# A change to a kernel

A Trainium2 kernel in raw Bass. Each change is traced through the code before it is run; then its result is given, and at the end why.

## The inputs

From the reference program:

~~~python
D_MODEL = 2048
BATCH = 1
SEQ = 256
DEPTH = 1
MEM_LEN = 256
EPS = 1e-6
NEG_INF = -1e30
ROPE_THETA = 500000.0
Q_BLOCK = 128
DA_HEADS = 8
DA_DK = 64
DA_DV = 2 * DA_DK
NSA_HEADS = 16
NSA_GROUPS = 4
NSA_HPG = NSA_HEADS // NSA_GROUPS
NSA_DK = 64
CMP_LEN = 32
CMP_STRIDE = 16
CMP_HIDDEN = 128
SEL_LEN = 64
SEL_TOPK = 16
WINDOW = 512
FORCE_BONUS = 100.0
ROPE_DIM = DA_DK // 4
X_HEADS = 4
X_DH = 128
PEER_HEADS = 8
PEER_NKEYS = 128
PEER_EXPERTS = PEER_NKEYS * PEER_NKEYS
PEER_DQ = 256
PEER_TOPK = 16
PEER_CHUNK = 128
SPLIT_SIZES = (DA_HEADS * 2 * DA_DK, DA_HEADS * 2 * DA_DK, DA_HEADS * DA_DV,
               NSA_HEADS * NSA_DK, 6 * NSA_GROUPS * NSA_DK, NSA_HEADS * 3, 2 * D_MODEL)
IN_COLS = sum(SPLIT_SIZES)
SPLIT_POINTS = [int(o) for o in np.cumsum(SPLIT_SIZES)[:-1]]
kernel_name = 'hybrid_diffattn_nsa_peer_block'
~~~

The reference program's inputs, by name, type and shape:

~~~text
x: float32 [1, 256, 2048]
mem: float32 [1, 256, 2048]
positions: int32 [1, 256]
norm_mix_g: float32 [1, 2048]
w_in: float32 [1, 2048, 9776]
da_lambda_q1: float32 [1, 64]
da_lambda_k1: float32 [1, 64]
da_lambda_q2: float32 [1, 64]
da_lambda_k2: float32 [1, 64]
da_subln_g: float32 [1, 128]
nsa_cmp_pos: float32 [1, 32, 64]
nsa_cmpk_w1: float32 [1, 2048, 128]
nsa_cmpk_w2: float32 [1, 128, 64]
nsa_cmpv_w1: float32 [1, 2048, 128]
nsa_cmpv_w2: float32 [1, 128, 64]
w_branch_da: float32 [1, 1024, 2048]
w_branch_nsa: float32 [1, 1024, 2048]
w_out: float32 [1, 2048, 2048]
norm_x_g: float32 [1, 2048]
norm_mem_g: float32 [1, 2048]
w_xq: float32 [1, 2048, 512]
w_xkv: float32 [1, 2048, 1024]
w_xo: float32 [1, 512, 2048]
norm_ffn_g: float32 [1, 2048]
peer_wq: float32 [1, 2048, 2048]
peer_keys1: float32 [1, 128, 128]
peer_keys2: float32 [1, 128, 128]
peer_u: float32 [1, 16384, 2048]
peer_v: float32 [1, 16384, 2048]
norm_final_g: float32 [2048]
~~~

## The kernel

This version passes the check below. Parts that the changes do not touch are left out, as marked.

~~~python
import math
from contextlib import ExitStack
import numpy as np
import concourse.bass as bass
from concourse import mybir
F32 = mybir.dt.float32
U32 = mybir.dt.uint32
I32 = mybir.dt.int32
F32R = mybir.dt.float32r
ALU = mybir.AluOpType
ACT = mybir.ActivationFunctionType
AX = mybir.AxisListType
P = 128
D = 2048
S = 256
C = S // P
KT = D // P
NW = 512
PIECES = 8
KS = KT // PIECES
# ... lines 21 to 29 left out
NG_COLS = N_H * 3
# ... lines 31 to 38 left out
X_H, X_DH = 4, 128
X_SCALE = X_DH ** -0.5
PH, PK, NKEYS = 8, 16, 128
UNITS = PH * C
HW = 2 * NKEYS
HK = KS * NW // HW
HP = PIECES // 2
T_KV, T_QKV, T_NG, T_BG, T_BR, T_WO, T_XQ, T_XO, T_PQ = 0, 2, 13, 14, 22, 26, 30, 31, 32
N_TILES = 36
N_QKV, N_BG, N_BR, N_WO, N_PQ = 11, 8, 4, 4, 4
A_PQ = T_XO
H_MEM, H_X, H_OT, H_MIX, H_X2, H_OX, H_X3 = 0, 8, 16, 24, 32, 40, 42
# ... lines 51 to 59 stand in the diff
LAG = 2
# ... lines 61 to 66 stand in the diff
def raw_slot(g):
    if g < 2 * HP:
        return 11 + g
    return g if g < 11 else (g - 11) % 8
# ... lines 71 to 84 left out
        self.eng, self.sem, self.n, self.var, self.per = eng, sem, 0, None, 0
# ... lines 86 to 95 left out
def block_program(nc, x, mem, positions, norm_mix_g, w_in, lq1, lk1, lq2, lk2, subln_g, cmp_pos, ck1, ck2,
# ... lines 97 to 99 left out
    with ctx:
        def sb(name, shape, dt=F32):
            return ctx.enter_context(nc.sbuf_tensor(name, shape, dt))
        def sem(name):
            return ctx.enter_context(nc.semaphore(name))
# ... lines 105 to 127 left out
        xn3 = xn3_t[:, :, :]
# ... lines 129 to 143 left out
        later = big[:, 4 * D:4 * D + 6144]
        xf = big[:, 7 * D:9 * D].rearrange("p (k s) -> p k s", k=KT)
# ... lines 146 to 156 left out
        kT = arena[:, 1024:1280]
        Sc, Pr, at = ([m[:, f:f + 1024].rearrange("p (b n) -> p b n", b=2) for m in (arena, later)] for f in (1536, 2560, 3584))
        dqk = arena[:, 4608:5120].rearrange("p (c t n) -> p c t n", c=C, t=2)
# ... lines 160 to 165 stand in the diff
        raw_pieces = [wq[:, s, :, :] for s in range(8)] + [later[:, f:f + KS * NW].rearrange("p (k n) -> p k n", k=KS) for f in (2048, 3072, 5120)] + [wb[:, s, :, :] for s in range(8)]
        scores = later[:, 0:UNITS * 256]
        qpT = later[:, 4096:5120].rearrange("p (j s) -> p j s", j=4)
        half_mix = big[:, 2048:2560]
        vmem = sb("vmem", [P, C, NW])
        kxT = sb("kxT", [P, X_H, S])
# ... lines 172 to 198 left out
        sums = sb("sums", [P, 6, 4])
        rec = sb("rec", [P, 8])
# ... lines 201 to 209 left out
        kxT_flat = kxT[:, :, :].rearrange("p h s -> p (h s)")
        wk = vmem_flat[:, 0:256].rearrange("p (t n) -> p t n", t=2)
        wk2 = vmem_flat[:, 256:512]
        top = sb("top", [P, 2, PK])
        topi = sb("topi", [P, 2, PK], U32)
        topf = sb("topf", [P, 2, PK])
        cand = vmem_flat[:, 512:768].rearrange("p (a b) -> p a b", a=PK)
        sc16 = sb("sc16", [P, PK])
        ci = sb("ci", [P, PK], U32)
# ... lines 219 to 234 left out
        B = [psum[:, n * NW:(n + 1) * NW] for n in range(8)]
# ... lines 236 to 251 left out
        tp_ready = [sem(f"tp_ready{b}") for b in range(2)]
        tp_free = [sem(f"tp_free{b}") for b in range(2)]
        consts_ready, sq_done, ms_done, rstd_done, xn_done = map(sem, ("consts_ready", "sq_done", "ms_done", "rstd_done", "xn_done"))
        dve_steps, act_steps, pool_steps = map(sem, ("dve_steps", "act_steps", "pool_steps"))
        angle_ready, sin_done, rope_done = map(sem, ("angle_ready", "sin_done", "rope_done"))
        lam_in, lam_exp = sem("lam_in"), sem("lam_exp")
        cmp_staged, blk_ready, hid_ready, hid_done, cmp_ready, cmp_done = map(sem, ("cmp_staged", "blk_ready", "hid_ready", "hid_done", "cmp_ready", "cmp_done"))
        staged, sc_ready, sc_free, nm_ready, exp_done = map(sem, ("staged", "sc_ready", "sc_free", "nm_ready", "exp_done"))
        da_ready, pt_ready, at_ready, pv_ready, ev_done = map(sem, ("da_ready", "pt_ready", "at_ready", "pv_ready", "ev_done"))
        dT_ready, dT_free, nqT_ready, nqT_free, kT_ready, kT_free, cs_ready, cs_free, pcT_ready, pcT_free = map(sem, (
            "dT_ready", "dT_free", "nqT_ready", "nqT_free", "kT_ready", "kT_free", "cs_ready", "cs_free", "pcT_ready", "pcT_free"))
        cm_ready, cexp_done, cp_ready = map(sem, ("cm_ready", "cexp_done", "cp_ready"))
        subln_sq, subln_ms, subln_rstd, subln_done, mix_ready, h_done = map(sem, ("subln_sq", "subln_ms", "subln_rstd", "subln_done", "mix_ready", "h_done"))
        idx_ready, idx_v_ready = map(sem, ("idx_ready", "idx_v_ready"))
        pool_turns, pe_turns, dve_turns = map(sem, ("pool_turns", "pe_turns", "dve_turns"))
        u_landed = [sem(f"u_landed{r}") for r in range(RING)]
        v_landed = [sem(f"v_landed{r}") for r in range(RING)]
        dot_done, v_used, route_scores, route_exp, gelu_done, ga_ready, diag_ready, vacc_free, y_done = map(
# ... lines 270 to 276 stand in the diff
        def last_slot(j):
            return (v_ring, u_ring)[j % 2][:, j % (2 * RING) // 2, :]
        def last_landed(eng, j):
            r, turn = j % (2 * RING) // 2, j // (2 * RING) + 1
# ... lines 281 to 288 left out
        def head_wide(piece):
            return piece.rearrange("p k n -> p (k n)").rearrange("p (k n) -> p k n", k=HK)
# ... lines 291 to 296 left out
        def _(sp):
# ... lines 298 to 350 left out
            def raw_piece(g):
                s = raw_slot(g)
                if g < 2 * HP:
                    src = pq_heads[g % HP][:, :, g // HP * HW:(g // HP + 1) * HW]
                    dst = head_wide(raw_pieces[s])
                else:
                    tile, n = 1 + (g - 2 * HP) // PIECES, g % PIECES
                    src = pq[n][:, :, tile * NW:(tile + 1) * NW]
                    dst = raw_pieces[s]
                sp.dma_start(dst, src).then_inc(wq_landed[s], 16)
            for n in range(PIECES):
                load(n, T_XQ, xq[n])
            sp.wait_ge(w_used, T_XQ * PIECES + WR)
            for g in range(HP):
                raw_piece(g)
            for i in range(WR):
                sp.wait_ge(w_split, T_XQ * PIECES + WR + i + 1 + WR)
                xo_piece(i)
            for i in range(WR, PIECES):
                sp.wait_ge(w_used, T_XQ * PIECES + WR + (i - WR) // 2 + 1 + WR)
                xo_piece(i)
            sp.wait_ge(w_used, T_XO * PIECES + WR)
            sp.dma_start(grow, norm_ffn_g[0].partition_broadcast(P)).then_inc(grow_landed, 16)
            for g in range(HP, 2 * HP):
                raw_piece(g)
# ... lines 376 to 383 stand in the diff
                    sp.wait_ge(xo_done, X_H + (g - 11) // 2 + 1)
                else:
                    sp.wait_ge(wq_used, g - 7)
                raw_piece(g)
            sp.wait_ge(wq_used, RAWS)
            sp.dma_start(gfin[:, :], norm_final_g.partition_broadcast(P)).then_inc(gfin_landed, 16)
            sp.wait_ge(y_done, 1)
            last_landed(sp, PK - 2)
            sp.dma_start(out_v[:, 0, :], xn3[:, 0, :]).then_inc(out_landed, 16)
            for n in range(2):
                for q, ready, count in ((n, y_act, n + 1), (n + 2, y_done, n + 2)):
                    sp.wait_ge(ready, count)
                    sp.dma_start(out_v[:, 1, q * NW:(q + 1) * NW], xn3[:, 1, q * NW:(q + 1) * NW]).then_inc(out_landed, 16)
            sp.wait_ge(out_landed, 16 * 5)
        @block.gpsimd
        def _(pool):
# ... lines 400 to 463 left out
            def fetch_u(u, j, par):
                r = j % RING
                pool.wait_ge(dot_done, u * 16 + (j + 1))
                if not isinstance(u, int):
                    pool.sem_inc(pool_turns, 1)
                nc.gpsimd.indirect_dma_start(u_ring[:, r, :], None, peer_u[0],
                                             bass.IndirectOffsetOnAxis(ap=idx_u[par][:, j:j + 1], axis=0)).then_inc(u_landed[r], 16)
# ... lines 471 to 482 left out
            def fetch_last(j):
# ... lines 484 to 490 left out
                nc.gpsimd.indirect_dma_start(last_slot(j), None, peer_v[0],
                                             bass.IndirectOffsetOnAxis(ap=idx_v[1][:, j:j + 1], axis=0)
                                             ).then_inc((v_landed, u_landed)[j % 2][k % RING], 16)
            def both_rows(u, par, more=True):
                for j in range(PK):
# ... lines 496 to 501 left out
                    else:
                        if j + U_LEAD == PK:
                            pool.wait_ge(v_used, UNITS * 16 + (RING - 32))
# ... lines 505 to 507 left out
            def step(u, par, more=True):
                pool.wait_ge(v_used, u * 16 + (RING - 32))
                pool.sem_inc(pool_turns, 1)
                keep_indices(u - 1, 1 - par)
                both_rows(u, par, more)
            pool.wait_ge(idx_first, 1)
# ... lines 514 to 539 stand in the diff
                if j % 2 == 0:
                    if ahead == PK:
                        pool.wait_ge(idx_ready, 4)
                    fetch_u(2 + ahead // PK, ahead % PK, ahead // PK)
                    ahead += 1
# ... lines 545 to 557 left out
        def _(pe):
            def tp_begin(n):
                pe.wait_ge(tp_free[n % 2], n // 2 + 1)
                return B[2 + n % 2]
            def evacuated(n):
                pe.wait_ge(tp_free[n % 2], n // 2 + 2)
# ... lines 564 to 568 left out
            def transposes(n, tiles):
                bank = tp_begin(n)
                pe.sem_inc(pe_turns, 1)
                transpose_all(bank, tiles).then_inc(tp_ready[n % 2], 1)
            def part(tile, acc, n, lhs, bank=0, first=0, final=PIECES - 1, cols=NW):
                pe.wait_ge(w_split, tile * PIECES + (n + 1 + WR))
                for c in range(C):
                    if n == first:
                        pe.wait_ge((acc_free if bank == 0 else nacc_free)[c], acc + 1)
                    for k in range(KS):
                        hi, lo = (lhs[:, t, (n - first) * KS + k, c * P:(c + 1) * P] for t in range(2))
                        w_h, w_l = (ws[:, n % WR, t, k, 0:cols] for t in range(2))
                        dst = B[bank + c][:, 0:cols]
# ... lines 582 to 632 left out
            for n in range(PIECES):
# ... lines 634 to 636 left out
                for k in range(KS):
                    kk = n * KS + k
                    w_h, w_l = (ws[:, n % WR, t, k, 0:NG_COLS] for t in range(2))
                    dst = B[0][0:NG_COLS, 0:S]
# ... lines 641 to 684 left out
            with pe.Fori(0, N_G) as g:
                for j in range(2):
                    step = g * 2 + j
                    U = [g * 12 + (6 * j + u) for u in range(6)]
# ... lines 689 to 831 left out
            def qx_transposes(c):
                pe.wait_ge(act_steps, 5 + 2 * c)
# ... lines 834 to 845 left out
            def XS(v):
                c, hp = v // 2, v % 2
                for m in range(2):
                    last = nc.tensor.matmul(B[X_BANKS[v]][:, m * S:(m + 1) * S], qxT[:, 2 * hp + m, c * P:(c + 1) * P],
                                            kxT[:, 2 * hp + m, :], start=True, stop=True)
                last.then_inc(sc_ready, 1)
# ... lines 852 to 880 stand in the diff
                                            start=(k == 0), stop=(k == X_H - 1))
                    if k == X_H - 1:
# ... lines 883 to 893 stand in the diff
                    kk = n * HK + k
                    last = nc.tensor.matmul(B[c][:, 0:HW], xf[:, kk, c * P:(c + 1) * P], head_wide(raw_pieces[raw_slot(n)])[:, k, :],
                                            start=(kk == 0), stop=(kk == KT - 1))
                if c == 1:
                    last.then_inc(wq_used, 1)
                elif n == HP - 1:
                    last.then_inc(acc0_ready, 1)
            def h0_transposes(c):
                pe.wait_ge(act_steps, 8 + c)
                transposes(G_H0T[c], [(stage_b[:, c, t * P:(t + 1) * P], t * P) for t in range(2)])
            def h0_scores(c):
                evacuated(G_H0T[c])
                bank = tp_begin(G_H0S[c])
# ... lines 907 to 924 stand in the diff
            def h1_scores():
                evacuated(G_H1T)
                bank = tp_begin(G_H1S)
                for c in range(C):
                    for half in range(2):
                        last = nc.tensor.matmul(bank[:, (2 * c + half) * P:(2 * c + half + 1) * P],
                                                qpT[:, 2 + half, c * P:(c + 1) * P], keysT[:, half, :],
                                                start=True, stop=True)
                last.then_inc(tp_ready[1], 1)
            def raw_tile_piece(i, n):
                g = 2 * HP + (i - 1) * PIECES + n
                pe.wait_ge(wq_landed[raw_slot(g)], 16 * raw_turn(g))
                if n == 0 and i == 1:
                    pe.wait_ge(act_steps, 9)
                for c in range(C):
                    if n == 0 and i > 1:
                        pe.wait_ge(acc_free[c], i + A_PQ + 1)
                    for k in range(KS):
                        last = nc.tensor.matmul(B[c], xf[:, n * KS + k, c * P:(c + 1) * P], raw_pieces[raw_slot(g)][:, k, :],
                                                start=(n == 0 and k == 0), stop=(n == PIECES - 1 and k == KS - 1))
                    if c == C - 1:
                        last.then_inc(wq_used, 1)
                    elif n == PIECES - 1:
                        last.then_inc(acc0_ready, 1)
# ... lines 949 to 954 left out
            def tile_scores(i):
                for c in range(C):
                    pe.wait_ge(tp_free[c], i * 2 + GQ // 2 + 2)
                for hh in range(2):
# ... lines 959 to 963 left out
                    last.then_inc(tp_ready[hh], 1)
            def v_slot(u, c, j, first=False, final=False):
                r = j % RING
                pe.wait_ge(v_landed[r], u * 64 + 16 * (j // RING + 1))
# ... lines 968 to 976 left out
            pe.wait_ge(sc_free, 48 + LAG)
            for c in range(C):
                pe.wait_ge(nacc_free[c], 1 + N_BR)
# ... lines 980 to 1024 stand in the diff
            for i in range(1, N_PQ):
                for n in range(2 if i == 1 else 0, PIECES):
                    raw_tile_piece(i, n)
# ... lines 1028 to 1038 left out
            for c in range(C):
                pe.wait_ge(acc_free[c], A_PQ + N_PQ + 1)
                pe.wait_ge(tp_free[c], (GQ + 14) // 2 + 2)
# ... lines 1042 to 1054 left out
        def _(act):
            A = nc.scalar.activation
# ... lines 1057 to 1083 left out
            def four(n):
                return B[2 + n % 2].rearrange("p (t s) -> p t s", t=4)
# ... lines 1086 to 1097 left out
            def evac(n, dst, src):
                act.wait_ge(tp_ready[n % 2], n // 2 + 1)
                A(dst, src, ACT.Copy).then_inc(tp_free[n % 2], 1)
# ... lines 1101 to 1172 left out
            def x_exps(v):
                act.wait_ge(nm_ready, 48 + v + 1)
                act.wait_ge(pt_ready, 48 + v + 1)
                for m in range(2):
                    last = A(Pr[1][:, v % 2, m * S:(m + 1) * S], B[X_BANKS[v]][:, m * S:(m + 1) * S], ACT.Exp,
                             scale=X_SCALE, bias=x_nmx[:, v, m:m + 1], accum_out=sums[:, v, 1 + m:2 + m])
                last.then_inc(exp_done, 1)
            def copy_pt(U, u, nt, x=0):
                act.wait_ge(pt_ready, U + 1 + LAG)
                act.wait_ge(pv_ready, U + 1)
                A(at[x][:, u % 2, 0:nt * P], B[6][:, 0:nt * P], ACT.Copy).then_inc(at_ready, 1)
            with act.Fori(0, N_G) as g:
                for j in range(2):
                    step = g * 2 + j
                    U = [g * 12 + (6 * j + u) for u in range(6)]
# ... lines 1188 to 1266 left out
            def x_query(c):
                copy_acc(c, T_XQ, T_XQ, stage_b[:, c, :], 2)
                act.wait_ge(acc_free[c], T_XQ + 2)
                act.sem_inc(act_steps, 2)
# ... lines 1271 to 1279 stand in the diff
                A(stage_b[:, c, :], h[:, c, q * NW:(q + 1) * NW], ACT.Square, accum_out=h_ssq[:, c, q:q + 1]).then_inc(h_sq, 1)
                act.wait_ge(h_sq, 4 * c + q + 1)
            x_query(0)
            x_query_T(0)
            x_exps(0), x_exps(1)
            x_query(1)
# ... lines 1286 to 1302 stand in the diff
                        act.wait_ge(acc0_ready, i + (A_PQ + 1))
                    else:
                        act.wait_ge(wq_used, i * PIECES + 2 * HP)
                    A(stage_b[:, c, :], B[c], ACT.Copy, scale=rstd[:, 6 + c:7 + c]).then_inc(acc_free[c], 1)
                    act.wait_ge(acc_free[c], i + (A_PQ + 2))
                    act.sem_inc(act_steps, 1)
                for c in range(C):
                    act.wait_ge(tp_ready[c], i * 2 + (GQ // 2 + 1))
                    A(qpT[:, :, c * P:(c + 1) * P], four(c), ACT.Copy).then_inc(tp_free[c], 1)
                for hh in range(2):
                    act.wait_ge(tp_ready[hh], i * 2 + (GQ // 2 + 2))
                    A(scores[:, bass.ds(i * 1024 + 512 * hh, 512)] if not isinstance(i, int) else scores[:, i * 1024 + 512 * hh:i * 1024 + 512 * hh + 512],
                      B[2 + hh], ACT.Copy).then_inc(tp_free[hh], 1)
            def route_softmax(u):
                act.wait_ge(route_scores, u + 1)
                A(ex[:, :], sc16[:, :], ACT.Exp, bias=nsc[:, :], accum_out=exs[:, 0:1]).then_inc(route_exp, 1)
            def h0_query(c):
                if c == 0:
                    act.wait_ge(acc0_ready, A_PQ + 1)
                else:
                    act.wait_ge(wq_used, HP)
# ... lines 1324 to 1341 stand in the diff
            for c in range(C):
                act.wait_ge(acc_free[c], A_PQ + 2)
            act.sem_inc(act_steps, 1)
            evac(G_H1T, qpT[:, 2:4, :], B[2].rearrange("p (t s) -> p t s", t=2))
            evac(G_H1S, scores[:, 2 * HW:4 * HW], B[3])
            route_softmax(1)
            query_tile(1)
            def gelu(par, u):
                act.wait_ge(dot_done, u * 16 + (16 + RING))
                A(act_u[:, :], dots[:, par, :], ACT.Gelu, scale=rstd[:, 6 + par:7 + par]).then_inc(gelu_done, 1)
            def diagonals(par, u, js):
                for j in js:
# ... lines 1354 to 1361 stand in the diff
            gelu(1, 1)
            diagonals(0, 0, range(RING, 12))
            route_softmax(3)
# ... lines 1365 to 1379 left out
            def last_diagonals(ps):
                for p in ps:
                    act.wait_ge(v_used, (UNITS - 1) * 16 + (p + 1))
                    A(diag[:, p % RING, :], ident[:, :], ACT.Copy, scale=ga[:, 1, 2 * p:2 * p + 1]).then_inc(diag_ready, 1)
# ... lines 1384 to 1396 left out
        def _(dve):
# ... lines 1398 to 1562 left out
            with dve.Fori(0, N_G) as g:
                link.loop(g, ATT_STEPS)
                for j in range(2):
                    step = g * 2 + j
                    U = [g * 12 + (6 * j + u) for u in range(6)]
# ... lines 1568 to 1704 left out
            def XEV(v):
                c, hp, bank = v // 2, v % 2, B[5 if v == 1 else 7]
                dve.wait_ge(pv_ready, 48 + v + 1 + LAG)
                link(V.reciprocal(rec[:, 2 * v:2 * v + 2], sums[:, v, 1:3]))
                V.tensor_tensor(ox[:, c, 256 * hp:256 * hp + 256].rearrange("p (m d) -> p m d", m=2), bank[:, 0:256].rearrange("p (m d) -> p m d", m=2),
                                rec[:, 2 * v:2 * v + 2].unsqueeze(2).broadcast_to([P, 2, P]), ALU.mult).then_inc(ev_done, 1)
# ... lines 1711 to 1717 stand in the diff
                V.tensor_scalar(x_nmx[:, v, :], x_max[:, v, :], -X_SCALE, None, ALU.mult).then_inc(nm_ready, 1)
            def xo_out(p):
# ... lines 1720 to 1726 stand in the diff
            def mean_h(c):
                dve.wait_ge(h_sq, 4 * c + 3)
                link(V.reduce_sum(h_msq[:, c, 0:1], h_ssq[:, c, 0:3], axis=AX.X))
                link(V.tensor_scalar(h_msq[:, c, 1:2], h_msq[:, c, 0:1], 1.0 / D, EPS, ALU.mult, ALU.add))
                dve.wait_ge(h_sq, 4 * c + 4)
                V.scalar_tensor_tensor(out=msq[:, 6 + c:7 + c], in0=h_ssq[:, c, 3:4], scalar=1.0 / D, in1=h_msq[:, c, 1:2],
                                       op0=ALU.mult, op1=ALU.add).then_inc(ms_done, 1)
            def best8(src, vals, ids):
                dve.sem_inc(dve_turns, 1)
                link(V.max(vals[:, 0:8], src))
                dve.sem_inc(dve_turns, 1)
            def next8(src, scratch, vals, ids):
                link(V.match_replace(scratch, vals[:, 0:8], src, -3.0e38))
                dve.sem_inc(dve_turns, 1)
# ... lines 1741 to 1748 stand in the diff
                link(last)
                dve.sem_inc(dve_turns, 1)
                for src, scratch, vals, ids in halves:
                    V.max_index(ids[:, 0:8], vals[:, 0:8], src)
                for src, scratch, vals, ids in halves:
                    last = V.match_replace(scratch, vals[:, 0:8], src, -3.0e38)
                link(last)
                dve.sem_inc(dve_turns, 1)
                for src, scratch, vals, ids in halves:
                    last = V.max(vals[:, 8:16], scratch)
                link(last)
                dve.sem_inc(dve_turns, 1)
                for src, scratch, vals, ids in halves:
# ... lines 1762 to 1770 stand in the diff
                link(V.tensor_scalar(ab[:, 1, cols], ci[:, cols], PK - 1, None, ALU.bitwise_and))
                link(V.tensor_copy(abf[:, :, cols], ab[:, :, cols]))
                for t in range(2):
                    last = V.tensor_tensor(onehot[:, t, cols, :], abf[:, t, cols].unsqueeze(2).broadcast_to([P, n, PK]),
                                           iota16[:, :].unsqueeze(1).broadcast_to([P, n, PK]), ALU.is_equal)
# ... lines 1776 to 1788 left out
                V.scalar_tensor_tensor(out=idx_u[par][:, cols], in0=e12[:, 0, cols], scalar=float(NKEYS), in1=e12[:, 1, cols],
                                       op0=ALU.mult, op1=ALU.add).then_inc(ready, 1)
# ... lines 1791 to 1815 stand in the diff
                dve.wait_ge(route_exp, u + 1)
                link(V.reciprocal(exs[:, 1:2], exs[:, 0:1]))
                link(V.tensor_scalar(gw[:, par, :], ex[:, :], exs[:, 1:2], None, ALU.mult))
            XMX(0), XMX(1)
# ... lines 1820 to 1836 stand in the diff
                dve.wait_ge(dot_done, u * 16 + (j + RING))
                V.scalar_tensor_tensor(out=product, in0=u_ring[:, r, :], scalar=1.0, in1=xn3[:, par, :], op0=ALU.mult, op1=ALU.mult,
# ... lines 1839 to 1842 left out
                    dve.wait_ge(diag_ready, u * 16 - 16)
                V.tensor_tensor(ga[:, par, :], act_u[:, :], gw[:, par, :], ALU.mult).then_inc(ga_ready, 1)
# ... lines 1845 to 1854 stand in the diff
                if j == 12:
                    route_weights(1, 1)
            def step(u, par, route_next, weigh_last=True):
                for j in range(PK):
                    dot(u, par, j)
                    if route_next and j == 3:
                        route_keys(scores[:, bass.ds(u * 256 + 256, 256)] if not isinstance(u, int) else scores[:, u * 256 + 256:u * 256 + 512])
                    if route_next and j == 5:
# ... lines 1863 to 1869 stand in the diff
            dve.wait_ge(tp_free[1], G_H1S // 2 + 2)
            step(1, 1, True, False)
            step(2, 0, True, False)
            weigh(2, 0)
            for hh in range(2):
                dve.wait_ge(tp_free[hh], (GQ + 14) // 2 + 2)
# ... lines 1876 to 1954 left out
~~~

## The check

Each version is built for the chip and then run in the instruction-level simulator with its race detector on. The run must end, and the outputs must be finite and agree with the reference within bounds. A version can fail by a data race, a semaphore race, a deadlock, NaN or inf, wrong values, a read of memory that it has not written, or a refusal by the build. The simulator fills memory that was never written with NaN and refuses most reads of bytes that still belong to an earlier tile.

## Change 1, to the kernel above

~~~diff
--- before.py
+++ after.py
@@ -51,9 +51,9 @@
 N_MEM, N_X, N_X2, N_X3 = 0, 8, 16, 24
 G_MEM, G_POS, G_KEYS, G_MK, G_X, G_CMP, G_NG, G_ATT = 0, 8, 9, 10, 12, 20, 24, 26
 G_OT = G_ATT
-G_MIX, G_X2, G_QX, G_OX, G_X3 = (G_OT + n for n in (8, 16, 24, 26, 28))
-G_H0T, G_H0S = (G_X3 + 4, G_X3 + 10), (G_X3 + 5, G_X3 + 11)
-G_H1T, G_H1S = G_X3 + 12, G_X3 + 13
+G_MIX, G_X2, G_QX = (G_OT + n for n in (8, 16, 24))
+G_OX, G_X3, G_H0T, G_H0S = ((G_QX + n, G_QX + m) for n, m in ((2, 9), (3, 10), (7, 14), (8, 15)))
+G_H1T, G_H1S = G_QX + 16, G_QX + 17
 GQ = G_H1S + 1 - 4
 T_CMP = T_QKV + K_CMP // NW
 ATT_STEPS, ROUTE_STEPS = 56, 17
@@ -61,6 +61,7 @@
 RING = 4
 S_BANK = (4, 2)
 X_BANKS = (4, 5, 0, 1)
+XO_BANK = (4, 5, 4, 5, 6, 7, 1, 0)
 U_LEAD = 4
 QR = 19
 RAWS = 2 * HP + (N_PQ - 1) * PIECES
@@ -160,6 +161,7 @@
         nqs = arena[:, 5120:5632].rearrange("p (c t k d) -> p c t k d", c=C, t=2, k=2)
         kks = arena[:, 1280:1536].rearrange("p (c k d) -> p c k d", c=C, k=2)
         pcT = arena[0:N_CMP, 5632:6144].rearrange("p (t s) -> p t s", t=2)
+        x_at = [later[:, f:f + 512] for f in (3584, 2048)]
         qxT = later[:, 0:1024].rearrange("p (h s) -> p h s", h=X_H)
         oxT = later[:, 1024:2048].rearrange("p (h s) -> p h s", h=X_H)
         ox = later[:, 4608:5632].rearrange("p (c n) -> p c n", c=C)
@@ -270,7 +272,7 @@
             sem, ("dot_done", "v_used", "route_scores", "route_exp", "gelu_done", "ga_ready", "diag_ready", "vacc_free", "y_done"))
         wq_landed = [sem(f"wq_landed{r}") for r in range(QR)]
         wq_used = sem("wq_used")
-        xo_done, xo_free, h_sq, idx_first = sem("xo_done"), sem("xo_free"), sem("h_sq"), sem("idx_first")
+        xo_done, xo_free, h_sq, idx_first, rec_ready = map(sem, ("xo_done", "xo_free", "h_sq", "idx_first", "rec_ready"))
         h_last = sem("h_last")
         y_act, pre_done = sem("y_act"), sem("pre_done")
         v_added, last_sq, last_ms, last_rstd = map(sem, ("v_added", "last_sq", "last_ms", "last_rstd"))
@@ -376,8 +378,8 @@
             sp.wait_ge(ev_done, 48 + X_H + 1)
             for g in range(2 * HP, 2 * HP + 2):
                 raw_piece(g)
-            for b in range(2):
-                sp.wait_ge(tp_ready[b], (G_OX + b) // 2 + 1)
+            for n in G_OX:
+                sp.wait_ge(tp_ready[n % 2], n // 2 + 1)
             raw_piece(2 * HP + 2)
             for g in range(11, RAWS):
                 if g < 19:
@@ -514,26 +516,28 @@
             for j in range(RING):
                 fetch_u(0, j, 0)
             rsqrt(3, 1)
+            for j in range(RING, 8):
+                fetch_u(0, j, 0)
             pool.wait_ge(idx_ready, 1)
             keep_indices(0, 0)
-            for j in range(RING, 10):
+            for j in range(8, 12):
                 fetch_u(0, j, 0)
             pool.wait_ge(wq_used, 2 * HP)
             for j in range(RING):
                 fetch_v(0, j, 0)
-            for j in range(10, PK):
+            for j in range(12, PK):
                 fetch_u(0, j, 0)
             pool.wait_ge(idx_ready, 2)
             keep_indices(1, 1)
             for j in range(PK):
                 fetch_u(1, j, 1)
             pool.wait_ge(idx_ready, 3)
-            for j in range(U_LEAD):
+            for j in range(2 * RING):
                 fetch_u(2, j, 0)
-            ahead = U_LEAD
+            ahead = 2 * RING
             for j in range(RING, PK):
                 fetch_v(0, j, 0)
-                if (j - RING) % 3 != 2:
+                if j % 3 == 0:
                     fetch_u(2, ahead, 0)
                     ahead += 1
             for j in range(PK):
@@ -852,29 +856,33 @@
             def XT(v):
                 probs_T(48 + v, v, 4, exp_done, 48 + v + 1 + LAG, 1)
             def XV(v):
-                hp, a, bank = v % 2, at[1][:, v % 2, :], B[5 if v == 1 else 7]
+                hp, a, bank = v % 2, x_at[v % 2], B[5 if v == 1 else 7]
                 values(48 + v, [(bank[:, m * P:(m + 1) * P],
                                  [(a[:, (2 * m + kc) * P:(2 * m + kc + 1) * P], vmem[:, kc, (2 * hp + m) * P:(2 * hp + m + 1) * P]) for kc in range(2)])
                                 for m in range(2)], evs=48 if v == 1 else None)
             def ox_transposes(c):
                 pe.wait_ge(ev_done, 48 + 2 * c + 2 + 1)
-                transposes(G_OX + c, [(ox[:, c, t * P:(t + 1) * P], t * P) for t in range(X_H)])
+                transposes(G_OX[c], [(ox[:, c, t * P:(t + 1) * P], t * P) for t in range(X_H)])
             def xo_pass(p, ks=range(X_H)):
                 c, n = p // X_H, p % X_H
-                dst = B[4 + p % 2 if c == 0 else p]
+                dst = B[XO_BANK[p]]
                 for k in ks:
                     piece = 2 * n + k // KS
                     if k == 0:
                         if n == 0:
-                            evacuated(G_OX + c)
+                            evacuated(G_OX[c])
                         if p == 1:
                             pe.wait_ge(ev_done, 48 + 2 + 1)
-                        elif 2 <= p < 6:
+                        elif p in (2, 3):
                             pe.wait_ge(xo_free, p - 1)
+                        elif p == 4:
+                            pe.wait_ge(at_ready, 48 + X_H + 1)
+                        elif p == 5:
+                            pe.wait_ge(ev_done, 48 + X_H + 1)
                         elif p == 6:
-                            pe.wait_ge(at_ready, 48 + X_H + 1)
+                            pe.wait_ge(exp_done, 48 + X_H + LAG)
                         elif p == 7:
-                            pe.wait_ge(ev_done, 48 + X_H + 1)
+                            pe.wait_ge(act_steps, 8)
                     if c == 0 and k % KS == 0:
                         pe.wait_ge(wq_landed[piece], 16)
                     last = nc.tensor.matmul(dst, oxT[:, k, c * P:(c + 1) * P], raw_pieces[piece][:, k % KS, :],
@@ -883,11 +891,11 @@
                         last.then_inc(xo_done, 1)
             def x3_transposes(q, c):
                 pe.wait_ge(xn_done, N_X3 + 4 * c + q + 1)
-                transposes(G_X3 + 6 * c + q, [(xn3[:, c, (4 * q + t) * P:(4 * q + t + 1) * P], t * P) for t in range(4)])
+                transposes(G_X3[c] + q, [(xn3[:, c, (4 * q + t) * P:(4 * q + t + 1) * P], t * P) for t in range(4)])
             def h0_piece(n, c):
                 if c == 0:
                     pe.wait_ge(wq_landed[raw_slot(n)], 16)
-                evacuated(G_X3 + 6 * c + n)
+                evacuated(G_X3[c] + n)
                 if n == 0:
                     pe.wait_ge(exp_done, 48 + X_H + LAG)
                 for k in range(HK):
@@ -907,18 +915,19 @@
                 for half in range(2):
                     last = nc.tensor.matmul(bank[:, half * P:(half + 1) * P], qpT[:, half, c * P:(c + 1) * P], keysT[:, half, :],
                                             start=True, stop=True)
-                last.then_inc(tp_ready[1], 1)
-            def h1_piece(n):
+                last.then_inc(tp_ready[G_H0S[c] % 2], 1)
+            def h1_piece(n, c):
                 g = HP + n
-                pe.wait_ge(wq_landed[raw_slot(g)], 16)
+                if c == 0:
+                    pe.wait_ge(wq_landed[raw_slot(g)], 16)
                 if n == 0:
-                    pe.wait_ge(xo_free, 6)
-                for c in range(C):
-                    for k in range(HK):
-                        kk = n * HK + k
-                        last = nc.tensor.matmul(B[4 + c][:, 0:HW], xf[:, kk, c * P:(c + 1) * P], head_wide(raw_pieces[raw_slot(g)])[:, k, :],
-                                                start=(kk == 0), stop=(kk == KT - 1))
-                last.then_inc(wq_used, 1)
+                    pe.wait_ge(xo_free, 3 + c)
+                for k in range(HK):
+                    kk = n * HK + k
+                    last = nc.tensor.matmul(B[4 + c][:, 0:HW], xf[:, kk, c * P:(c + 1) * P], head_wide(raw_pieces[raw_slot(g)])[:, k, :],
+                                            start=(kk == 0), stop=(kk == KT - 1))
+                if c == 1:
+                    last.then_inc(wq_used, 1)
             def h1_transposes():
                 pe.wait_ge(act_steps, 10)
                 transposes(G_H1T, [(stage_b[:, c, HW + t * P:HW + (t + 1) * P], (2 * t + c) * P) for t in range(2) for c in range(C)])
@@ -980,45 +989,45 @@
             evacuated(G_QX)
             XS(0), XS(1)
             xq_piece(WR + 3, 1)
-            XT(0)
+            XT(0), XT(1), XV(0)
             qx_transposes(1)
-            XT(1), XV(0), XV(1)
+            XV(1)
             evacuated(G_QX + 1)
             for c in range(C):
                 pe.wait_ge(acc_free[c], T_XQ + 2)
-            XS(2), XS(3)
+            XS(2)
             ox_transposes(0)
-            xo_pass(0)
-            XT(2)
-            xo_pass(1, range(0, 2))
-            XT(3), XV(2)
-            xo_pass(1, range(2, 4))
-            XV(3)
+            XS(3)
+            xo_pass(0), xo_pass(1)
             x3_transposes(0, 0)
             xo_pass(2)
-            ox_transposes(1)
             x3_transposes(1, 0)
             xo_pass(3)
             x3_transposes(2, 0)
             h0_piece(0, 0), h0_piece(1, 0)
             x3_transposes(3, 0)
             h0_piece(2, 0), h0_piece(3, 0)
-            xo_pass(4, range(0, 1))
+            XT(2)
             h0_transposes(0)
-            xo_pass(4, range(1, 2))
+            XT(3)
             h0_scores(0)
-            xo_pass(4, range(2, 4)), xo_pass(5), xo_pass(6)
-            x3_transposes(0, 1)
-            xo_pass(7)
-            x3_transposes(1, 1)
-            x3_transposes(2, 1)
+            XV(2)
+            h1_piece(0, 0)
+            XV(3)
+            h1_piece(1, 0)
+            ox_transposes(1)
+            h1_piece(2, 0)
+            xo_pass(4), xo_pass(5), xo_pass(6), xo_pass(7)
+            for q in range(3):
+                x3_transposes(q, 1)
+            h1_piece(3, 0)
             h0_piece(0, 1), h0_piece(1, 1)
             x3_transposes(3, 1)
-            h0_piece(2, 1), h0_piece(3, 1), h1_piece(0)
+            h0_piece(2, 1), h0_piece(3, 1), h1_piece(0, 1), h1_piece(1, 1)
             h0_transposes(1)
-            h1_piece(1)
+            h1_piece(2, 1)
             h0_scores(1)
-            h1_piece(2), h1_piece(3), raw_tile_piece(1, 0)
+            h1_piece(3, 1), raw_tile_piece(1, 0)
             h1_transposes()
             raw_tile_piece(1, 1)
             h1_scores()
@@ -1271,9 +1280,9 @@
             def x_query_T(c):
                 evac(G_QX + c, qxT[:, :, c * P:(c + 1) * P], four(c))
             def ox_T(c):
-                evac(G_OX + c, oxT[:, :, c * P:(c + 1) * P], four(G_OX + c))
+                evac(G_OX[c], oxT[:, :, c * P:(c + 1) * P], four(G_OX[c]))
             def x3_T(q, c):
-                n = G_X3 + 6 * c + q
+                n = G_X3[c] + q
                 evac(n, xf[:, 4 * q:4 * q + 4, c * P:(c + 1) * P], four(n))
             def h_square(q, c):
                 act.wait_ge(h_done, 2 * N_WO + 4 * c + q + 1)
@@ -1286,17 +1295,14 @@
             x_query_T(1)
             ox_T(0)
             x_exps(2), x_exps(3)
-            copy_pt(50, 2, 4, 1)
-            copy_pt(51, 3, 4, 1)
             x3_T(0, 0)
             h_square(0, 0)
-            ox_T(1)
             x3_T(1, 0)
             h_square(1, 0)
             x3_T(2, 0)
             h_square(2, 0)
+            h_square(3, 0)
             x3_T(3, 0)
-            h_square(3, 0)
             def query_tile(i):
                 for c in range(C):
                     if c == 0:
@@ -1324,18 +1330,28 @@
                 act.wait_ge(rstd_done, norm_count(3, c))
                 A(stage_b[:, c, 0:HW], B[c][:, 0:HW], ACT.Copy, scale=rstd[:, 6 + c:7 + c]).then_inc(act_steps, 1)
             def h0_T(c):
-                evac(G_H0T[c], qpT[:, 0:2, c * P:(c + 1) * P], B[2][:, 0:2 * P].rearrange("p (t s) -> p t s", t=2))
+                evac(G_H0T[c], qpT[:, 0:2, c * P:(c + 1) * P], B[2 + G_H0T[c] % 2][:, 0:2 * P].rearrange("p (t s) -> p t s", t=2))
+            def x_out(v):
+                act.wait_ge(pv_ready, 48 + v + 1 + LAG)
+                act.wait_ge(rec_ready, v - 1)
+                for m in range(2):
+                    last = A(ox[:, 1, (2 * (v % 2) + m) * P:(2 * (v % 2) + m + 1) * P], B[7][:, m * P:(m + 1) * P], ACT.Copy,
+                             scale=rec[:, 2 * v + m:2 * v + m + 1])
+                last.then_inc(ev_done, 1)
             h0_query(0)
             h0_T(0)
+            x_out(2), x_out(3)
+            ox_T(1)
+            for q in range(3):
+                h_square(q, 1)
             for q in range(3):
                 x3_T(q, 1)
-                h_square(q, 1)
+            h_square(3, 1)
             x3_T(3, 1)
-            h_square(3, 1)
             route_softmax(0)
             h0_query(1)
             h0_T(1)
-            evac(G_H0S[1], scores[:, 256:512], B[3][:, 0:256])
+            evac(G_H0S[1], scores[:, 256:512], B[2 + G_H0S[1] % 2][:, 0:256])
             act.wait_ge(wq_used, 2 * HP)
             for c in range(C):
                 A(stage_b[:, c, HW:2 * HW], B[4 + c][:, 0:HW], ACT.Copy, scale=rstd[:, 6 + c:7 + c]).then_inc(acc_free[c], 1)
@@ -1354,8 +1370,8 @@
                     act.wait_ge(v_used, u * 16 + (j + 1))
                     A(diag[:, j % RING, :], ident[:, :], ACT.Copy, scale=ga[:, par, j:j + 1]).then_inc(diag_ready, 1)
             gelu(0, 0)
+            query_tile(2)
             route_softmax(2)
-            query_tile(2)
             act.wait_ge(ga_ready, 1)
             diagonals(0, 0, range(0, RING))
             query_tile(N_PQ - 1)
@@ -1711,7 +1727,7 @@
             def x_probs_T(v):
                 dve.wait_ge(pt_ready, 48 + v + 1 + LAG)
                 dve.wait_ge(pv_ready, 48 + v + 1)
-                V.tensor_copy(at[1][:, v % 2, :], B[6]).then_inc(at_ready, 1)
+                V.tensor_copy(x_at[v % 2], B[6]).then_inc(at_ready, 1)
             def XMX(v):
                 dve.wait_ge(sc_ready, 48 + v + 1 + LAG)
                 link(V.reduce_max(x_max[:, v, :], B[X_BANKS[v]].rearrange("p (m n) -> p m n", m=2), axis=AX.X))
@@ -1720,7 +1736,7 @@
                 c, n = p // X_H, p % X_H
                 dve.wait_ge(xo_done, p + 1)
                 cols = slice(n * NW, (n + 1) * NW)
-                V.tensor_tensor(h[:, c, cols], B[4 + p % 2 if c == 0 else p], h[:, c, cols], ALU.add).then_inc(xo_free, 1)
+                V.tensor_tensor(h[:, c, cols], B[XO_BANK[p]], h[:, c, cols], ALU.add).then_inc(xo_free, 1)
                 dve.wait_ge(xo_free, p + 1)
                 dve.sem_inc(h_done, 1)
                 V.tensor_tensor(xn3[:, c, cols], h[:, c, cols], grow[:, cols], ALU.mult).then_inc(xn_done, 1)
@@ -1741,8 +1757,8 @@
                 link(V.max(vals[:, 8:16], scratch))
                 dve.sem_inc(dve_turns, 1)
                 link(V.max_index(ids[:, 8:16], vals[:, 8:16], scratch))
-            def candidates():
-                halves = [(wk[:, t, :], wk2[:, t * P:(t + 1) * P], top[:, t, :], topi[:, t, :]) for t in range(2)]
+            def candidates(keys, scratch2, pairs):
+                halves = [(keys[:, t * P:(t + 1) * P], scratch2[:, t * P:(t + 1) * P], top[:, t, :], topi[:, t, :]) for t in range(2)]
                 dve.sem_inc(dve_turns, 1)
                 for src, scratch, vals, ids in halves:
                     last = V.max(vals[:, 0:8], src)
@@ -1762,9 +1778,11 @@
                     last = V.max_index(ids[:, 8:16], vals[:, 8:16], scratch)
                 link(last)
                 V.tensor_copy(topf[:, :, :], topi[:, :, :])
-                link(V.tensor_tensor(cand[:, :, :], top[:, 0, :].unsqueeze(2).broadcast_to([P, PK, PK]),
+                link(V.tensor_tensor(pairs.rearrange("p (a b) -> p a b", a=PK), top[:, 0, :].unsqueeze(2).broadcast_to([P, PK, PK]),
                                      top[:, 1, :].unsqueeze(1).broadcast_to([P, PK, PK]), ALU.add))
             cand_flat = cand[:, :, :].rearrange("p a b -> p (a b)")
+            wk_flat = wk[:, :, :].rearrange("p t n -> p (t n)")
+            first_keys, first_scratch = (kxT_flat[:, f:f + 256] for f in (512, 768))
             def decode(u, par, cols, ready):
                 n = cols.stop - cols.start
                 V.tensor_scalar(ab[:, 0, cols], ci[:, cols], 4, None, ALU.logical_shift_right)
@@ -1791,25 +1809,25 @@
             def max_score():
                 V.tensor_scalar(nsc[:, :], sc16[:, 0:1], -1.0, None, ALU.mult).then_inc(route_scores, 1)
             def route_keys(src):
-                link(V.tensor_copy(wk[:, :, :].rearrange("p t n -> p (t n)"), src))
-                candidates()
+                link(V.tensor_copy(wk_flat, src))
+                candidates(wk_flat, wk2, cand_flat)
             def route_pairs(u, par):
                 dve.wait_ge(route_exp, u)
                 best8(cand_flat, sc16, ci)
                 V.max_index(ci[:, 0:8], sc16[:, 0:8], cand_flat)
-                next8(cand_flat, wk2[:, :], sc16, ci)
+                next8(cand_flat, wk2, sc16, ci)
                 max_score()
                 decode(u, par, slice(0, PK), idx_ready)
             def first_route():
-                dve.wait_ge(tp_ready[1], G_H0S[0] // 2 + 1)
-                link(V.tensor_copy(wk[:, :, :].rearrange("p t n -> p (t n)"), B[3][:, 0:256]))
-                dve.sem_inc(tp_free[1], 1)
-                candidates()
-                best8(cand_flat, sc16, ci)
-                link(V.max_index(ci[:, 0:8], sc16[:, 0:8], cand_flat))
+                dve.wait_ge(tp_ready[G_H0S[0] % 2], G_H0S[0] // 2 + 1)
+                link(V.tensor_copy(first_keys, B[2 + G_H0S[0] % 2][:, 0:256]))
+                dve.sem_inc(tp_free[G_H0S[0] % 2], 1)
+                candidates(first_keys, first_scratch, first_keys)
+                best8(first_keys, sc16, ci)
+                link(V.max_index(ci[:, 0:8], sc16[:, 0:8], first_keys))
                 decode(0, 0, slice(0, 8), idx_first)
             def first_route_rest():
-                next8(cand_flat, wk2[:, :], sc16, ci)
+                next8(first_keys, first_scratch, sc16, ci)
                 max_score()
                 decode(0, 0, slice(8, PK), idx_ready)
             def route_weights(u, par):
@@ -1820,17 +1838,16 @@
             x_probs_T(0), x_probs_T(1)
             XEV(0), XEV(1), XMX(2), XMX(3)
             dve.wait_ge(grow_landed, 16)
-            xo_out(0)
-            XEV(2)
-            xo_out(1)
-            XEV(3)
-            xo_out(2), xo_out(3)
+            for p in range(X_H):
+                xo_out(p)
+            for v in (2, 3):
+                dve.wait_ge(exp_done, 48 + v + 1 + LAG)
+                V.reciprocal(rec[:, 2 * v:2 * v + 2], sums[:, v, 1:3]).then_inc(rec_ready, 1)
             mean_h(0)
+            x_probs_T(2), x_probs_T(3)
             first_route()
             for p in range(X_H, 2 * X_H):
                 xo_out(p)
-            mean_h(1)
-            first_route_rest()
             def dot(u, par, j):
                 r = j % RING
                 dve.wait_ge(u_landed[r], u * 64 + 16 * (j // RING + 1))
@@ -1845,10 +1862,14 @@
             dve.wait_ge(w_used, T_XO * PIECES + WR)
             for j in range(PK):
                 dot(0, 0, j)
+                if j == 0:
+                    mean_h(1)
                 if j == 1:
+                    first_route_rest()
+                if j == 3:
                     route_weights(0, 0)
                 if j == 7:
-                    dve.wait_ge(tp_free[1], G_H0S[1] // 2 + 2)
+                    dve.wait_ge(tp_free[G_H0S[1] % 2], G_H0S[1] // 2 + 2)
                     route_keys(scores[:, 256:512])
                 if j == 9:
                     route_pairs(1, 1)
@@ -1863,7 +1884,7 @@
                         route_pairs(u + 1, 1 - par)
                     if not weigh_last and j == 7:
                         weigh(u - 1, 1 - par)
-                    if route_next and j == 9:
+                    if route_next and j == (9 if weigh_last else 13):
                         route_weights(u + 1, 1 - par)
                 if weigh_last:
                     weigh(u, par)
~~~

### Trace

1. The diff, hunk by hunk.
- Transpose numbering: G_OX=(52,59), G_X3=(53,60), G_H0T=(57,64), G_H0S=(58,65), G_H1T=66, G_H1S=67. GQ stays 64.
- `XO_BANK`=(4,5,4,5,6,7,1,0).
- `x_at` is `later[3584:4096]` and `later[2048:2560]`.
- New semaphore `rec_ready`. SP's wait before raw piece 10 follows G_OX.
- Pool: fetch order for units 0 and 2.
- PE: xo passes get new banks and waits, `h1_piece` is split by c, and the schedule is new.
- ACT: `copy_pt(50/51)` is removed, `x_out` is added, and the squares and evacuations move.
- ACT: `query_tile(2)` now precedes `route_softmax(2)`.
- DVE: `first_route` works in `kxT_flat[512:1024]`; the reciprocals, `mean_h(1)`, `first_route_rest` and the route weights move.

2. Do the numbers match the PE order? PE issues 50, 51, 52 (`ox_transposes(0)`), 53, 54, 55, 56, 57 (`h0_transposes(0)`), 58, 59 (`ox_transposes(1)`), 60, 61, 62, 63, 64, 65, 66, 67, each once. ACT drains 52 to 57, then 59 to 67. DVE drains 58 with `dve.sem_inc(tp_free[G_H0S[0] % 2], 1)`. Number 58 uses B[2], and DVE waits for `tp_ready[0]` >= 30, which only 58 produces. Two engines increment `tp_free[0]`: 56 by ACT, 58 by DVE, 60 by ACT. `tp_begin(58)` waits for 30, which is the release of 56, and `tp_begin(60)` waits for 31, which is DVE's increment. The increments are therefore chained.

3. PSUM banks of the xo passes.
- p=0 takes B4. XS(0) used B4, and XT(0)'s wait on `exp_done` precedes it.
- p=1 takes B5 after `ev_done` 51, so XEV(1) has read it.
- p=2 and p=3 wait for `xo_free` 1 and 2, the readers of B4 and B5.
- p=4 takes B6 after `at_ready` 53, which is all four `x_probs_T`.
- p=5 takes B7 after `ev_done` 53, which is both `x_out`.
- p=6 takes B1 after `exp_done` 54, so `x_exps(3)` has read it.
- p=7 takes B0 after `act_steps` 8, which is `h0_query(0)`'s completion increment.

Does `h0_piece(0,1)` overwrite B1 before `xo_out(6)` reads it? Its own wait is only `exp_done` 54. PE has already run `x3_transposes(2, 1)`, which waits for `xn_done` 24+4+3=31. DVE gives that increment only after `dve.wait_ge(xo_free, 7)`, so the read is over. B0 closes likewise through `x3_transposes(3,1)` and `xn_done` 32, before `raw_tile_piece(1,0)`.

4. `h1_piece`. c=0 uses B4 after `xo_free` 3 (p=2 read), and c=1 uses B5 after `xo_free` 4 (p=3 read). Passes 4 to 7 leave both banks alone, so the open groups meet no other `start`. Transposes of 1- or 2-byte elements apart, the Trainium skill's page on PSUM makes a group's bits fall only by a first matmul in the same bank and quadrant. c=0 reads xf columns 0:128, complete after `h0_piece(3,0)`'s `evacuated(56)`. Does `wq_used` keep its meaning? `h0_piece(.,1)` gives 1 to 4 and `h1_piece(.,1)` gives 5 to 8, with c=0 issued earlier. `wq_used` 8 therefore covers both halves, and g=8 gives 9, agreeing with SP's `g - 7`.

5. Cross attention.
- XT(1) needs `x_exps(1)`, which ACT issues before `x_query(1)`. XV(0) needs `x_probs_T(0)`. Neither depends on `qx_transposes(1)`.
- `x_exps(2)` and (3) overwrite `Pr[1]` after `pt_ready` 51 and 52, which are XT(0) and XT(1).
- `x_probs_T(2)` overwrites `x_at[0]` after `pv_ready` 51 (XV(0)), and `x_probs_T(3)` after 52 (XV(1)).
- `h0_T(0)` writes `qpT`, that is `later[4096:4608]`, before XT(3). The old `at[1][:,1]` lay there, while `x_at[1]` is at 2048:2560, clear of oxT (1024:2048) and Pr (2560:3584).
- Raw pieces 8 and 9 cover 2048:4096 and wait for `ev_done` 53. Piece 10 covers `ox[:,1]` and waits for transpose 59.

6. `x_out(v)`. B7 is readable by ACT, and ox at 5120:5632 is SBUF. v=2 writes columns 0:256 and v=3 writes 256:512, scaled by `rec[:,4:6]` and `rec[:,6:8]`. `rec_ready` 1 and 2 cover the reciprocals, and these wait for `exp_done` 53 and 54, so the sums exist. Two engines now raise `ev_done`, but `x_out(2)` needs XV(2), which PE issues after `ox_transposes(0)` has passed 51, so the increments cannot interchange. The wait inside `values` is left out. Its explicit relaxation `evs=48 if v == 1` is consistent with the default waiting for the previous unit, which XV(3) needs for B7.

7. Is there a cycle in the first half? DVE runs xo_out 0 to 3, the reciprocals and `mean_h(0)`. ACT's `h_square(3,0)` now precedes `x3_T(3,0)` and needs only `xo_out(3)`. XT(2) follows `h0_piece(3,0)`. XT(3) needs `x_probs_T(2)`, which DVE reaches after `mean_h(0)`. XV(2), then `x_out(2)`, XV(3), `x_out(3)` and 59 run with `h0_T(0)` already issued. `h_square(0..2,1)` precede evacuations 60 to 62, and need only passes 4 to 6, which PE issues before those transposes. No cycle appears.

8. `first_route` storage. kxT heads 2 and 3 are `kxT_flat[512:1024]`, last read by XS(3). DVE passed `sc_ready` for XS(3) in `XMX(3)`. vmem is still live for XV(2) and XV(3), and the new keys, scratch and pairs avoid it. `candidates(first_keys, first_scratch, first_keys)` overwrites the keys only after the linked `match_replace` and later maxima. The homes of `onehot`, `e12` and `product` are left out; if `decode` wrote a vmem alias, it could race XV(3). Nothing printed places one there. `topf` and `sc16` stay untouched until `first_route_rest`, since `route_keys` comes at j=7.

9. Unit 0 on Pool. Fetches 4 to 7 use index columns 0:8, complete at `idx_first`, and wait for dots 0 to 3. `rsqrt(3,1)` precedes them and needs `mean_h(1)`, issued after dot 0, whose row is among the first four. `first_route_rest` follows dot 1 and needs no ACT result. Fetches 8 to 11 need dots up to 7. DVE's j=7 wait for evacuation 65 needs `route_softmax(0)`, fed at j=1, and `rstd`, fed by Pool's `rsqrt`. `route_weights(0,0)` at j=3 needs only that softmax.

10. Unit 2 on Pool. Eight early fetches wait up to `dot_done` 40, meaning unit 2's dot 3 is done. Before that, DVE in unit 1 needs only rows already requested, and `weigh(0,0)` is at j=7 of step 1. In the v loop j=6, 9, 12, 15 bring `ahead` from 8 to 12, the old end value (4+8). Row 11 waits for v slot 11, and ACT's `diagonals(0,0,range(RING,12))` supplies that before `route_softmax(3)`. No cycle closes.

11. `route_weights` at j=13 writes `gw[1-par]` after `weigh(u-1)` at j=7 read it. ACT overwrites `ex` for unit 3 only after step 2's `route_pairs`, later than step 1's j=13. `query_tile(2)` before `route_softmax(2)` waits on PE tile 2, fed by SP and `query_tile(1)`. The printed lines show no dependence on softmax 2.

12. Weighing. No fault is established. The riskiest new access is `first_route` running while XV(2) and XV(3) still read vmem; it is closed for the printed buffers by `first_keys, first_scratch = (kxT_flat[:, f:f + 256] ...)` and `XMX(3)`'s wait. What remains is a hidden alias or a hidden wait in `values`. The forecast is a pass.

Verdict before the run: it passes the check (chance of passing: 80 in 100).

### Result

The version passed the check. It also gave the right result on a Trainium2 chip.

## Why change 1 passed

A near version failed with a data race:

~~~text
RaceCondition: Single-core race (core 0)
WRITE(big_58) without proper synchronization with prior op READ(big_58) which is PE instruction #3773, but this WRITE is only synchronized with PE instructions through #3772.
Prior Instruction I-4309 :  PE Matmult wait:S[tp_free0]>=30 out=[dt.float32@banks_set+1024:[[4096, 128], [1, 128]]] in=[dt.float32@keysT_set:[[256, 128], [1, 128]], dt.float32@big_58_set+12288:[[19456, 128], [1, 128]]] start_tensor_calc=True stop_tensor_calc=True tile_size=(128, 128) tile_position=(0, 0) 
[cut]
~~~

From that version to this one (the hunks that bear on the fault; 3 others are left out):

~~~diff
--- before.py
+++ after.py
@@ -162,4 +162,5 @@
         kks = arena[:, 1280:1536].rearrange("p (c k d) -> p c k d", c=C, k=2)
         pcT = arena[0:N_CMP, 5632:6144].rearrange("p (t s) -> p t s", t=2)
+        x_at = [later[:, f:f + 512] for f in (3584, 2048)]
         qxT = later[:, 0:1024].rearrange("p (h s) -> p h s", h=X_H)
         oxT = later[:, 1024:2048].rearrange("p (h s) -> p h s", h=X_H)
@@ -856,5 +857,5 @@
                 probs_T(48 + v, v, 4, exp_done, 48 + v + 1 + LAG, 1)
             def XV(v):
-                hp, a, bank = v % 2, at[1][:, v % 2, :], B[5 if v == 1 else 7]
+                hp, a, bank = v % 2, x_at[v % 2], B[5 if v == 1 else 7]
                 values(48 + v, [(bank[:, m * P:(m + 1) * P],
                                  [(a[:, (2 * m + kc) * P:(2 * m + kc + 1) * P], vmem[:, kc, (2 * hp + m) * P:(2 * hp + m + 1) * P]) for kc in range(2)])
@@ -1727,5 +1728,5 @@
                 dve.wait_ge(pt_ready, 48 + v + 1 + LAG)
                 dve.wait_ge(pv_ready, 48 + v + 1)
-                V.tensor_copy(at[1][:, v % 2, :], B[6]).then_inc(at_ready, 1)
+                V.tensor_copy(x_at[v % 2], B[6]).then_inc(at_ready, 1)
             def XMX(v):
                 dve.wait_ge(sc_ready, 48 + v + 1 + LAG)
~~~

The change puts XT(3) between `h0_transposes(0)` and `h0_scores(0)`. So x_probs_T(3) can run while the first route's query is live in `qpT`. The old target `at[1][:, 1, :]` is `later[4096:4608]`, the same bytes as `qpT[:, 0:2, :]`. The line that keeps it right is `x_at = [later[:, f:f + 512] for f in (3584, 2048)]`: unit 3's copy lands at 2048:2560, between oxT (1024:2048) and Pr (2560:3584). Raw piece 8 takes those bytes only after `ev_done` 53.

The near version still copied into `at[1]`. Its message names the read: a matmul with wait `tp_free0>=30`, operands keysT and big at +12288, output at banks+1024. Since `later` starts at 8192, +12288 is `qpT`; +1024 is B[2]. That is `h0_scores(0)`, instruction #3773. The writer is cut, but likely is x_probs_T(3), whose `pt_ready` wait covers PE only through XT(3), issued just before, which fits "only synchronized with PE instructions through #3772". Nothing made that copy wait for the scores, and `h0_T(0)`'s write was exposed to it too (not run as a separate report).

The rule, from the message: a write must be ordered after the earlier read of its bytes. The overlap comes from the code. In the original kernel XT(3) and its copy came before `h0_query(0)`, because ACT ran `copy_pt(51, 3, 4, 1)` first.

The trace in hindsight. The forecast was right. Step 5 decided it: it saw that the old `at[1][:,1]` lay on `qpT` and that `x_at[1]` is clear of oxT and Pr. It did not name the endangered reader, `h0_scores(0)`, and step 12 ranked the vmem reuse as riskiest instead.

Step 5, "before XT(3)": the printed lines do not order `h0_T(0)`'s write before XT(3); `evacuated(G_H0T[c])` stands in `h0_scores`, after XT(3).
Step 3, "Its own wait is only `exp_done` 54": `h0_piece(0,1)` also has `evacuated(G_X3[c] + n)`, that is `evacuated(60)`.

Step 6 rested on the left-out body of `values`, step 8 on unprinted buffer homes, steps 9 and 10 partly on left-out fetch and diagonal lines. The pass shows no race or hang there in the simulated run.

To carry over. When a copy is moved past the first use of a buffer that aliases its target, compute both column ranges and check that the copy's waits cover that buffer's readers, or that the target has moved to dead bytes.
